# A change to a kernel

A Trainium2 kernel in Tile. Each change is traced through the code before it is run; then its result is given, and at the end why.

## The inputs

From the reference program:

~~~python
D_MODEL = 1024
BATCH = 1
SEQ = 256
DEPTH = 2
GRID_W = 64
CTX_LEN = 256
NA_HEADS = 8
HEAD_DIM = 64
NA_WIDTH = NA_HEADS * HEAD_DIM
WIN_H_MAX = 8
WIN_W = 16
QBLK_W = 16
KBLK_W = QBLK_W + WIN_W
ROPE_THETA = 100.0
HY_WIDTH = 512
HY_ORDER = 2
HY_SHORT = 3
HY_BANDS = 16
HY_EMB = 1 + 2 * HY_BANDS
HY_FILTER_HIDDEN = 64
HY_SIN_FREQ = 1.0
HY_MAX_DECAY = math.log(1e-2) / 0.3
HY_MIN_DECAY = math.log(1e-2) / 1.5
N_BRANCH = 2
IN_COLS = 3 * NA_WIDTH + (HY_ORDER + 1) * HY_WIDTH + N_BRANCH * D_MODEL
N_GROUPS = 4
EXPERTS_PER_GROUP = 8
N_EXPERTS = N_GROUPS * EXPERTS_PER_GROUP
TOP_K = 2
D_EXPERT = 256
EPS = 1e-6
F32 = jnp.float32
kernel_name = 'hybrid_natten_hyena_hmoe_block'
_drawn_inputs = setup_inputs
def setup_inputs(seed: int = 0) -> dict:
    key = jax.random.key(seed)
    ks = list(jax.random.split(key, 40))
    cnt = [0]
    def nrm(shape, scale):
        k = ks[cnt[0]]
        cnt[0] += 1
        return scale * jax.random.normal(k, shape, F32)
    D = D_MODEL
    G, E, F = N_GROUPS, EXPERTS_PER_GROUP, D_EXPERT
    return {
        'x': nrm((BATCH, SEQ, D), 1.0),
        'c': nrm((BATCH, D), 1.0),
        'ctx': nrm((BATCH, CTX_LEN, D), 1.0),
        'c_ctx': nrm((D,), 1.0),
        'ada_w': nrm((DEPTH, D, 6 * D), 0.5 * D ** -0.5),
        'ada_b': nrm((DEPTH, 6 * D), 0.02),
        'norm_mix': 1.0 + nrm((DEPTH, D), 0.05),
        'norm_ffn': 1.0 + nrm((DEPTH, D), 0.05),
        'w_in': nrm((DEPTH, D, IN_COLS), D ** -0.5),
        'q_norm': 1.0 + nrm((DEPTH, HEAD_DIM), 0.05),
        'k_norm': 1.0 + nrm((DEPTH, HEAD_DIM), 0.05),
        'rpb': nrm((DEPTH, NA_HEADS, 2 * WIN_H_MAX - 1, 2 * WIN_W - 1), 0.1),
        'short_w': nrm((DEPTH, HY_SHORT, (HY_ORDER + 1) * HY_WIDTH), 0.5),
        'short_b': nrm((DEPTH, (HY_ORDER + 1) * HY_WIDTH), 0.02),
        'flt_w1': nrm((DEPTH, HY_EMB, HY_FILTER_HIDDEN), HY_EMB ** -0.5),
        'flt_b1': nrm((DEPTH, HY_FILTER_HIDDEN), 0.1),
        'flt_w2': nrm((DEPTH, HY_FILTER_HIDDEN, HY_FILTER_HIDDEN), HY_FILTER_HIDDEN ** -0.5),
        'flt_b2': nrm((DEPTH, HY_FILTER_HIDDEN), 0.1),
        'flt_w3': nrm((DEPTH, HY_FILTER_HIDDEN, 2 * HY_ORDER * HY_WIDTH), HY_FILTER_HIDDEN ** -0.5),
        'hy_skip': nrm((DEPTH, HY_ORDER, HY_WIDTH), 1.0),
        'w_br_a': nrm((DEPTH, NA_WIDTH, D), NA_WIDTH ** -0.5),
        'w_br_b': nrm((DEPTH, HY_WIDTH, D), HY_WIDTH ** -0.5),
        'w_out': nrm((DEPTH, D, D), D ** -0.5),
        'w_group': nrm((DEPTH, D, G), D ** -0.5),
        'b_group': nrm((DEPTH, G), 0.01),
        'w_router': nrm((DEPTH, D, G * E), D ** -0.5),
        'b_router': nrm((DEPTH, G * E), 0.01),
        'moe_w1': nrm((DEPTH, G, E, D, F), D ** -0.5),
        'moe_w3': nrm((DEPTH, G, E, D, F), D ** -0.5),
        'moe_w2': nrm((DEPTH, G, E, F, D), F ** -0.5),
    }
def setup_inputs(seed=0):
    import zlib
    import numpy as np
    out = dict(_drawn_inputs(seed))
    spreads = {}
    factors = {'q_norm': 8.0,
     'k_norm': 8.0,
     'rpb': 23.03,
     'short_b': 6.476,
     'flt_b1': 5.444,
     'flt_b2': 4.581,
     'b_group': 7.448,
     'b_router': 5.667}
    for name, (base, spread) in spreads.items():
        noise = np.random.default_rng([zlib.crc32(name.encode()), seed]).standard_normal(out[name].shape)
        drawn = base * np.exp(spread * noise) if base else spread * noise
        out[name] = jnp.asarray(drawn.astype(out[name].dtype))
    for name, factor in factors.items():
        out[name] = (out[name] * factor).astype(out[name].dtype)
    return out
~~~

## The kernel

This version passes the check below. Parts that the changes do not touch are left out, as marked.

~~~python
import math
from contextlib import ExitStack
import numpy as np
import concourse.bass as bass
import concourse.tile as tile
from concourse import mybir
from concourse.bass import ds
F32 = mybir.dt.float32
F32R = mybir.dt.float32r
BF16 = mybir.dt.bfloat16
I32 = mybir.dt.int32
AF = mybir.ActivationFunctionType
ALU = mybir.AluOpType
AX = mybir.AxisListType
P = 128
D = 1024
KC = 8
NH = 8
NEG = -1.0e30
EPS = 1e-6
CAP = 64
# ... lines 22 to 44 left out
def _constants():
    cst = np.zeros((P, 720), np.float32)
# ... lines 47 to 66 left out
    tt = (t.astype(np.float32) / np.float32(255)).astype(np.float32)
# ... lines 68 to 78 left out
    dcy = np.stack([dec, decb], 0).reshape(2, P, 2, 512).transpose(1, 0, 2, 3).reshape(P, 2048).copy()
# ... lines 80 to 82 left out
    return dict(cst=cst, fmain=fmain, gtab=gtab, zt=zt, dcy=dcy, iotr=iotr)
def _pack(inp):
# ... lines 85 to 87 left out
    cc = np.zeros((P, KC, 32), np.float32)
# ... lines 89 to 110 left out
    sw = np.concatenate([f["short_w"], f["short_b"][:, None, :]], 1)
# ... lines 112 to 120 left out
    flt = np.zeros((2, 2, 64, 258 + 1024), np.float32)
# ... lines 122 to 127 left out
    flt = flt.reshape(2, P, 258 + 1024)
# ... lines 129 to 134 left out
    ws = np.clip(qc - 8, 0, 48)
# ... lines 136 to 141 left out
class Prog:
    def __init__(self, ctx, tc, a, out, dbg=None, stop=None):
        self.tc, self.nc, self.a, self.out, self.dbg, self.stop = tc, tc.nc, a, out, dbg or {}, stop
        nc = self.nc
        self.sp = ctx.enter_context(tc.tile_pool(name="slots", bufs=1))
        self.tp = ctx.enter_context(tc.tile_pool(name="tmp", bufs=1))
        self.cp = ctx.enter_context(tc.tile_pool(name="cst", bufs=1))
        self.pp = ctx.enter_context(tc.tile_pool(name="ps", bufs=1, space=bass.MemoryType.PSUM))
        self.dp = ctx.enter_context(tc.tile_pool(name="dr", bufs=1, space=bass.MemoryType.DRAM))
# ... lines 151 to 156 left out
    def S(self, k, shape, dt=F32, name="s"):
        return self.sp.tile(shape, dt, tag=f"s{k}", name=self.nm(name))
    def T4(self, shape, dt=F32, name="t4"):
        return self.tp.tile(shape, dt, tag="t4", bufs=2, name=self.nm(name))
    def T2(self, shape, dt=F32, name="t2"):
        return self.tp.tile(shape, dt, tag="t2", bufs=4, name=self.nm(name))
    def TH(self, shape, dt=F32, name="th"):
        return self.tp.tile(shape, dt, tag="th", bufs=2, name=self.nm(name))
    def M2(self, shape, dt=F32, name="m2"):
        return self.tp.tile(shape, dt, tag="m2", bufs=2, name=self.nm(name))
    def st(self, shape, tag, bufs=2, dt=F32):
        return self.cp.tile(shape, dt, tag=tag, bufs=bufs, name=self.nm(tag))
    def ps(self, tag, shape=None, dt=F32):
        banks = self.banks[tag]
        k = banks[self.pi.get(tag, 0) % len(banks)]
        self.pi[tag] = self.pi.get(tag, 0) + 1
        return self.pp.tile(shape or [P, 512], dt, tag=f"p{k}", name=self.nm("p" + tag))
    def load(self, k, ap, shape, name="w", dt=F32):
        t = self.S(k, [P, 2048], dt, name)
        self.nc.sync.dma_start(t, ap)
        if len(shape) == 3:
            return t.rearrange("p (a b) -> p a b", a=shape[1])
        if len(shape) == 4:
            return t.rearrange("p (a b c) -> p a b c", a=shape[1], b=shape[2])
        return t
    def tt(self, out, a, b, op, eng=None):
        (eng or self.nc.vector).tensor_tensor(out=out, in0=a, in1=b, op=op)
    def act(self, out, in_, func=AF.Copy, **kw):
        self.nc.scalar.activation(out, in_, func, **kw)
    def split(self, hi, lo, src, eng=None, act_hi=True):
# ... lines 187 to 199 left out
    def rsq(self, out, in_, n, shape):
        nc = self.nc
        t = self.st(shape, "rsq", 2)
        nc.vector.tensor_scalar(out=t, in0=in_, scalar1=1.0 / n, scalar2=EPS, op0=ALU.mult, op1=ALU.add)
# ... lines 204 to 208 left out
    def build(self):
        nc, a = self.nc, self.a
        self.filter_hidden()
        cst = self.cp.tile([P, 592], F32, name="cst")
        nc.sync.dma_start(cst, a["cst"][:, 0:592])
        up = self.M2([P, P], name="up")
        nc.sync.dma_start(up, a["cst"][:, 592:720])
        self.ident = cst[:, 0:128]
        self.ones = cst[:, 128:256]
        self.iota = cst[:, 256:320]
        self.cos = cst[:, 320:448].rearrange("p (q d) -> p q d", q=2)
        self.sin = cst[:, 448:576].rearrange("p (q d) -> p q d", q=2)
        self.cst = cst
        self.sums = [self.dp.tile([2 * n * P, D], F32, name=f"ybuf{n}") for n in (4, 2)]
        self.rows = [self.dp.tile([n * P, D], F32, name=f"h2d{n}") for n in (4, 2)]
        self.mh = self.cp.tile([P, 32], F32, name="mh")
        nc.vector.memset(self.mh, -0.5)
        self.ub = self.cp.tile([P, 256], BF16, name="ub")
        nc.vector.tensor_copy(self.ub[:, 0:P], cst[:, 128:256])
        nc.vector.tensor_copy(self.ub[:, P : 2 * P], up)
        self.idr = self.cp.tile([P, P], F32R, name="idr")
        nc.vector.tensor_copy(self.idr, cst[:, 0:128])
        self.cc = self.cp.tile([P, KC, 32], F32, tag="cc", name="cc")
        nc.sync.dma_start(self.cc, a["cc"].rearrange("p (k m) -> p k m", k=KC))
        self.act(self.cc, self.cc, AF.Silu)
        self.e0 = self.cp.tile([P, 32], F32, name="e0")
        nc.vector.memset(self.e0, 0.0)
        nc.vector.memset(self.e0[:, 0:1], 1.0)
        self.modd = self.dp.tile([2, 4, 2, D], F32, name="modd")
        self.CM = [self.cp.tile([P, 2, 2, KC], F32, name=f"CM{l}") for l in range(2)]
        self.AB = [self.cp.tile([P, 2, 2, KC], F32, name=f"AB{l}") for l in range(2)]
        self.nmix = self.cp.tile([P, 2, KC], F32, name="nmix")
        nc.sync.dma_start(self.nmix, a["nmix"])
        self.pend_ada = []
        for l in range(2):
            for g in range(3):
                for kc in range(KC if 3 * l + g < 4 else 0):
                    self.pend_ada.append((l, g, kc))
# ... lines 247 to 253 stand in the diff
            if self.stop and self.stop.endswith(str(l)):
                return
    def ada_step(self, slot):
        nc = self.nc
# ... lines 258 to 260 left out
        w = self.load(slot, self.a["ada"][3 * l + g, kc], [P, 2048], "ada")
        if kc == 0:
            self.ada_ps = self.ps("D")
            self.ada_md = self.M2([P, 512], name="md")
            nc.sync.dma_start(self.ada_md, self.a["adab"][l, g])
        for j in range(4):
            nc.tensor.matmul(
                self.ada_ps[32 * j : 32 * j + 32, :], self.cc[:, kc, :], w[:, 512 * j : 512 * j + 512],
# ... lines 269 to 272 left out
    def ada_sums(self, n, slots, ka):
# ... lines 274 to 280 left out
        for half in range(2):
            w = self.load(slots[half], self.a["adaj"][g - 1, j, half], [P, 4, 512], "ada")
            for k4 in range(4):
                c = self.cc[:, 4 * half + k4, 0:1]
# ... lines 285 to 289 left out
            self.ada_ps = self.ps("D")
# ... lines 291 to 294 left out
    def ada_finish(self, l, g):
# ... lines 296 to 299 left out
            pt = self.ps("D", [P, 4, P])
# ... lines 301 to 308 left out
        else:
# ... lines 310 to 314 left out
            pt = self.ps("D", [P, 4, P])
# ... lines 316 to 319 left out
                nc.vector.tensor_copy(self.CM[l][:, 2 - g, s, :].rearrange("p (j b) -> p j b", j=2),
                                      v[:, 2:4, :, s] if g == 1 else v[:, 0:2, :, s])
            for j in range(4):
# ... lines 323 to 329 stand in the diff
            self.split(wsp[:, 0], wsp[:, 1], ws[n // 2][:, :, n % 2 * P : n % 2 * P + P])
            parts.append(wsp)
        return ws, parts
    def bcast(self, l, pidx, k, ns):
        t = self.T4([P, 1, D], name="bc") if k is None else self.S(k, [P, 2, D], name="bc")
        for s in range(ns):
            self.nc.sync.dma_start(t[:, s, :], self.modd[l, pidx, s : s + 1, :].partition_broadcast(P)[:, 0, :])
        return t
    def layer(self, l):
        nc, a = self.nc, self.a
        full = l == 0
        nt = 4 if full else 2
        ns = nt // 2
        nw = nt * P
        prm = self.st([P, 176], "prm", 1)
# ... lines 345 to 351 stand in the diff
            return wslots[(wi[0] - 1) % len(wslots)]
        aring, ai = [6, 7, 8, 9, 12, 4, 5], [0]
        def aslot():
            ai[0] += 1
            return aring[(ai[0] - 1) % len(aring)]
        def wsslot():
            wsi[0] += 1
            return wss[(wsi[0] - 1) % len(wss)]
# ... lines 360 to 369 left out
        def head(tiles):
            i0, n = tiles[0], len(tiles)
            for i in tiles:
# ... lines 373 to 375 left out
                x_ = xs[i // 2][:, i % 2, :]
                if full:
                    rs = self.st([P, 1], "rs", 4)
                    ss = self.st([P, 2], "ss", 4)
                    j = self.T4([P, D], name="sqj")
                    self.act(j, x_, AF.Square, accum_out=ss[:, 0:1])
# ... lines 382 to 384 left out
                nc.vector.tensor_scalar(out=xn[i // 2][:, i % 2, :], in0=x_, scalar1=rs, scalar2=None, op0=ALU.mult)
            for kc in range(KC):
# ... lines 387 to 392 left out
                for s in range(i0 // 2, i0 // 2 + n // 2):
                    b = 2 * s - i0
                    self.act(hf[:, b : b + 2, :], pt[:, b : b + 2, :], AF.Identity,
                             scale=self.AB[l][:, 0, s, kc : kc + 1], bias=self.AB[l][:, 1, s, kc : kc + 1])
                h_, l_ = hpart(kc, i0 * P, (i0 + n) * P)
                self.split(h_, l_, hf.rearrange("p i t -> p (i t)"), act_hi=False)
        if full:
            head([0, 1, 2, 3])
# ... lines 401 to 410 stand in the diff
            else:
                wsp = self.S(wsslot(), [P, 2, KC, P], F32R, name="wsp")
                (self.wsplit if full or wsi[0] > 6 else self.split)(wsp[:, 0], wsp[:, 1], w[:, :, mt * P : mt * P + P])
# ... lines 414 to 419 left out
            x1 = self.S(12, [P, 4, 512], name="x1")
            x2 = self.S(13, [P, 4, 512], name="x2")
        else:
# ... lines 423 to 433 stand in the diff
            for i in range(nt):
                nc.tensor.transpose(tr[:, i, :], uq[:, i // 2, i % 2, :], self.ident)
            cs = slice((m % 4) * P, (m % 4) * P + P)
# ... lines 437 to 442 left out
        for c in range(6):
            if not full and c < 2:
                w = self.early[0][c]
            else:
                w = self.load(wslot(), a["win"][l, 6 + c], [P, KC, 256], "win")
            for mt in range(2):
# ... lines 449 to 452 left out
                u = self.TH([P, nw], name="u") if m < 8 else x2[:, m - 8, :]
                self.act(u, pt, AF.Identity, scale=sw[:, m, 1:2], bias=sw[:, m, 3:4])
                pv_, uv = pt.rearrange("p (s t) -> p s t", s=ns), u.rearrange("p (s t) -> p s t", s=ns)
                nc.vector.scalar_tensor_tensor(out=uv[:, :, 1:256], in0=pv_[:, :, 0:255], scalar=sw[:, m, 0:1],
                                               in1=uv[:, :, 1:256], op0=ALU.mult, op1=ALU.add)
                nc.vector.scalar_tensor_tensor(out=uv[:, :, 0:255], in0=pv_[:, :, 1:256], scalar=sw[:, m, 2:3],
                                               in1=uv[:, :, 0:255], op0=ALU.mult, op1=ALU.add)
                if m < 8:
# ... lines 461 to 470 stand in the diff
            wss[:] = [7, 8]
            wslots[:] = [4, 5]
            aring[:] = [6, 9]
# ... lines 474 to 477 left out
        def qkv():
            for c in (4, 5, 2, 3, 0, 1):
                w = self.load(wslot(), a["win"][l, c], [P, KC, 256], "win")
                ntq = nt if c < 2 else 4
                pts = [self.ps("A", [P, 256]) for i in range(ntq)]
                for half in range(2):
# ... lines 484 to 493 left out
                    yield
                for _ in range(2 if full else 0):
# ... lines 496 to 498 left out
        if full:
            ft = self.ft
        else:
            ft = self.load_ft(20)
        gshape = [P, 2, 2, 2, P]
        gt = self.S(19, gshape, F32R, name="gt") if full else self.T4(gshape, F32R, name="gt")
# ... lines 505 to 509 left out
        def conv_freq(zin, H):
# ... lines 511 to 513 left out
            for j in range(2):
                Z = []
                for s4 in (j, 2 + j):
                    pz = self.ps("B")
                    for r in range(2):
                        self.mm3(pz, (ft[:, 0, r, s4, :], ft[:, 1, r, s4, :]), (zin[:, 0, r, :], zin[:, 1, r, :]),
                                 r == 0, r == 1)
                    Z.append(pz)
# ... lines 522 to 545 left out
                pz = self.ps("C")
# ... lines 547 to 559 left out
                pz = self.ps("B", [P, 2, P])
# ... lines 561 to 571 left out
        for _ in qkv_steps:
# ... lines 573 to 598 left out
            pt = self.ps("D", [P, 4, P])
# ... lines 600 to 602 left out
        for which, raw in ((1, kraw), (0, qraw)):
            for i in range(nt if which == 0 else 4):
# ... lines 605 to 613 left out
                if i < 2:
                    c1 = self.T2([P, NH, 64], name="c1")
                    c2 = self.T2([P, NH, 64], name="c2")
# ... lines 617 to 676 left out
            pt = self.ps("D", [P, 4, P])
# ... lines 678 to 683 left out
                pv = self.ps("C", [P, 256])
# ... lines 685 to 687 left out
                    sc = [self.ps("B") for _ in range(2)]
# ... lines 689 to 732 left out
        for br in (1, 0):
            for half in range(2):
                w = self.load(wslot(), a["wbr"][l, br, half], [P, 4, 512], "wbr")
                for g2 in range(2):
                    wsp = self.S(wsslot(), [P, 2, 4, 256], F32R, name="wsp")
                    self.wsplit(wsp[:, 0], wsp[:, 1], w[:, :, g2 * 256 : g2 * 256 + 256])
                    for mm in range(2):
# ... lines 740 to 753 left out
                        if br == 0:
                            self.tt(g_, g_, sg(8 + m), ALU.add)
                            yh, yl = yy(m)
                            self.act(yh, g_, scale=0.5)
                            nc.vector.scalar_tensor_tensor(out=yl, in0=g_, scalar=0.5, in1=yh.bitcast(F32),
                                                           op0=ALU.mult, op1=ALU.subtract)
        V = nc.vector
# ... lines 761 to 772 left out
        for s in range(ns):
            self.tt(wrs[:, s], wr, self.CM[l][:, 1, s, :].unsqueeze(2).to_broadcast([P, KC, 36]), ALU.mult)
            pb = self.ps("C", [P, 36])
# ... lines 776 to 778 left out
            self.tt(wrs[:, s], wr, self.CM[l][:, 0, s, :].unsqueeze(2).to_broadcast([P, KC, 36]), ALU.mult)
        g1b = self.bcast(l, 0, 16 if full else None, ns)
        if full:
            xm = self.load_x(14, 15)
# ... lines 783 to 795 stand in the diff
                for kk in range(2):
                    yh, yl = yy(2 * k + kk)
                    self.mm3(pts[i], (yh[:, i * P : i * P + P], yl[:, i * P : i * P + P]),
                             (wsp[:, 0, kk, :], wsp[:, 1, kk, :]), 2 * k + kk == 0, 2 * k + kk == 7)
# ... lines 800 to 803 left out
            for kh in range(2):
                w = self.load(wslot(), a["wout"][l, half, kh], [P, 4, 512], "wout")
                for k2 in range(2):
                    wsp = self.S(wsslot(), [P, 2, 2, 512], F32R, name="wsp")
                    self.wsplit(wsp[:, 0], wsp[:, 1], w[:, 2 * k2 : 2 * k2 + 2, :])
                    wsps.append(wsp)
                    for i in range(0 if half else nt):
                        mms(i, 2 * kh + k2, wsp)
            for i in range(nt):
                for k in range(4 if half else 0):
                    mms(i, k, wsps[k])
                x_ = xm[i // 2][:, i % 2, hs]
                xg = self.T2([P, 512], name="xg")
                self.tt(xg, pts[i], g1b[:, i // 2, hs], ALU.mult)
                self.tt(x_, x_, xg, ALU.add)
                pt = self.ps("B", [P, 4, P])
                for k4 in range(4):
                    nc.tensor.transpose(pt[:, k4, :], x_[:, k4 * P : k4 * P + P], self.ident)
                xt = self.T2([P, 4, P], name="xmT")
                self.act(xt, pt)
                pl = self.ps("C", [P, 36])
# ... lines 825 to 828 left out
                else:
                    V.tensor_copy(lg[:, i, :], pl)
                self.act(xg, x_, AF.Square, accum_out=ssq[i][:, half : half + 1])
        for i in range(nt):
            self.tap("xm", xm[i // 2][:, i % 2, :], (l, i))
        if self.stop == f"merge{l}":
            return
        self.moe(l, nt, ns, xm, ssq, rtr, lg, bb)
    def load_x(self, *slots):
        xs = []
        for j, k in enumerate(slots):
# ... lines 840 to 842 left out
            xs.append(t)
        return xs
    def load_ft(self, k):
        ft = self.S(k, [P, 2, 2, 4, P], F32R, name="ft")
        self.nc.gpsimd.dma_start(ft, self.a["fmain"].rearrange("p (x r k q) -> p x r k q", x=2, r=2, k=4))
        return ft
    def sin_reduced(self, dst, src):
        nc = self.nc
        t = self.T2([P, 256], name="sr")
        c1, c2 = 6.28125, 2.0 * math.pi - 6.28125
# ... lines 853 to 855 left out
        nc.vector.scalar_tensor_tensor(out=src, in0=t, scalar=-c2, in1=src, op0=ALU.mult, op1=ALU.add)
        nc.vector.tensor_scalar(out=src, in0=src, scalar1=math.pi, scalar2=-math.pi, op0=ALU.min, op1=ALU.max)
        self.act(dst, src, AF.Sin)
# ... lines 859 to 866 stand in the diff
        for l in range(2):
            sc = fl[:, 896 * l : 896 * l + 896]
            nc.sync.dma_start(sc[:, 0:258], a["flt"][l, :, 0:258])
            hid = []
            for n in range(2):
                ph = self.ps("B", [P, 256])
                lhs = sc[0:33, 0:128] if n == 0 else sc[0:64, 128:256]
                nc.tensor.matmul(ph, lhs, zt[0:33, :] if n == 0 else hid[0][0:64, :], start=True, stop=True)
                ar = self.TH([P, 256], name="ar")
                nc.vector.tensor_scalar(out=ar, in0=ph, scalar1=sc[:, 256 + n : 257 + n], scalar2=None, op0=ALU.add)
# ... lines 877 to 897 stand in the diff
        for r in range(2):
            hfb = []
            for d in range(2):
                ph = self.ps(pB)
                hf = slice(64 * d, 64 * d + 64)
                nc.tensor.matmul(ph, hid[hf, r * P : r * P + P], w3[hf, o * 512 : o * 512 + 512], start=True, stop=True)
                hx = self.T2([P, 512], name="hx")
                self.tt(hx, ph, dcy[:, d, r, :], ALU.mult)
                hfb.append(hx)
            for q, op in ((0, ALU.add), (1, ALU.subtract)):
# ... lines 908 to 910 left out
            ab = self.TH([P, 512], name="ab")
# ... lines 912 to 915 left out
            abs_.append(ab)
            nc.tensor.matmul(pn, self.ones, ab, start=r == 0, stop=r == 1)
        sk = skb[:, o * 512 : o * 512 + 512]
        nc.vector.scalar_tensor_tensor(out=sk, in0=pn, scalar=EPS, in1=sk, op0=ALU.add, op1=ALU.mult)
        pcn = self.ps(pC, [P, 4])
        for cm in range(4):
# ... lines 922 to 930 stand in the diff
                pz = self.ps(pA)
                for r in range(2):
                    self.mm3(pz, (ft[:, 0, r, 2 * q + j, :], ft[:, 1, r, 2 * q + j, :]),
# ... lines 934 to 939 left out
    def moe(self, l, nt, ns, xm, ssq, rtr, lg, bb):
        nc, a = self.nc, self.a
        full = l == 0
        sy0, sy1 = (17, 18) if full else (10, 13)
        if full:
            sc2b = self.bcast(l, 2, sy0, ns)
            sh2b = self.bcast(l, 1, sy1, ns)
        else:
            b2 = self.S(sy0, [P, 2, D], name="bc")
            for s in range(2):
                nc.sync.dma_start(b2[:, s, :], self.modd[l, 2 - s, 0:1, :].partition_broadcast(P)[:, 0, :])
            sc2b, sh2b = b2[:, 0:1, :], b2[:, 1:2, :]
        rss = []
        for i in range(nt):
            self.tt(ssq[i][:, 0:1], ssq[i][:, 0:1], ssq[i][:, 1:2], ALU.add)
            rs = self.st([P, 1], "rs", 4)
            self.rsq(rs, ssq[i][:, 0:1], D, [P, 1])
            rss.append(rs)
            nc.vector.scalar_tensor_tensor(out=lg[:, i, :], in0=lg[:, i, :], scalar=rs, in1=bb[:, i // 2, :],
                                           op0=ALU.mult, op1=ALU.add)
        V = nc.vector
# ... lines 961 to 970 left out
        def first_max(src, w, tag):
            mx = st3(1, "m" + tag)
            V.tensor_reduce(out=mx, in_=src, axis=AX.X, op=ALU.max)
            oh = st3(w, "o" + tag)
            self.tt(oh, src, mx.to_broadcast([P, nt, w]), ALU.is_equal)
            rv = st3(w, "r" + tag)
            self.tt(rv, oh, self.rev[:, 0:w].unsqueeze(1).to_broadcast([P, nt, w]), ALU.mult)
            m2 = st3(1, "n" + tag)
            V.tensor_reduce(out=m2, in_=rv, axis=AX.X, op=ALU.max)
            self.tt(oh, rv, m2.to_broadcast([P, nt, w]), ALU.is_equal)
            return oh, mx
        rev = scr[:, 1168:1200] if full else scr[:, 712:744]
        V.tensor_scalar(out=rev, in0=iot[:, 0:32], scalar1=-1.0, scalar2=64.0, op0=ALU.mult, op1=ALU.add)
# ... lines 984 to 986 left out
        V.tensor_scalar(out=pen, in0=goh, scalar1=-NEG, scalar2=NEG, op0=ALU.mult, op1=ALU.add)
        em = st3(32, "em")
        self.tt(em.rearrange("p i (g e) -> p i g e", g=4), el.rearrange("p i (g e) -> p i g e", g=4),
                pen.unsqueeze(3).to_broadcast([P, nt, 4, 8]), ALU.add)
        o1, m1 = first_max(em, 32, "a")
        V.scalar_tensor_tensor(out=em, in0=o1, scalar=2.0 * NEG, in1=em, op0=ALU.mult, op1=ALU.add)
        o2, m2 = first_max(em, 32, "b")
        sel = st3(32, "sel")
        selb = self.cp.tile([P, 4, 32], BF16, tag="selb", bufs=1, name=self.nm("selb"))
        self.tt(selb[:, 0:nt, :], o1, o2, ALU.add)
        self.tt(sel, o1, o2, ALU.add)
# ... lines 998 to 1007 stand in the diff
            for j in range(i + 1):
                nc.tensor.matmul(pq[:, i, :], up_b if j == i else ones_b, selb[:, j, :], start=j == 0, stop=j == i)
# ... lines 1010 to 1026 stand in the diff
        xts = (1, 17) if full else (1, 0)
        def onehot(q):
            pq = self.T2([P, nt, 4, CAP], BF16, name="pq")
# ... lines 1030 to 1057 stand in the diff
            z["xg"] = xg = self.S(xgs[q % 2], [P, 2, D], name="xg")
            if q < 2:
                nc.gpsimd.memset(xg, 0.0)
            for j in range(2):
# ... lines 1062 to 1069 stand in the diff
        self.act(ge, ge, AF.Exp)
        gp = st3(1, "gp")
        V.tensor_reduce(out=gp, in_=ge, axis=AX.X, op=ALU.add)
        V.reciprocal(gp, gp)
        ex = st3(1, "ex")
        self.tt(ex, m2, m1, ALU.subtract)
        self.act(ex, ex, AF.Exp)
        dn = st3(1, "dn")
        V.tensor_scalar(out=dn, in0=ex, scalar1=1.0, scalar2=None, op0=ALU.add)
        V.reciprocal(dn, dn)
        w1_ = st3(1, "w1")
        self.tt(w1_, gp, dn, ALU.mult)
        w2_ = st3(1, "w2")
        self.tt(w2_, w1_, ex, ALU.mult)
        cw = st3(32, "cw")
        c2 = st3(32, "c2")
# ... lines 1086 to 1097 stand in the diff
        cwd = self.dp.tile([P, nt, NEXP], F32, name=self.nm("cwd"))
        nc.sync.dma_start(posd, pos[:, 0:nt, :])
        nc.sync.dma_start(cwd, cw)
        pc = self.ps("C", [P, 32])
        for i in range(nt):
            nc.tensor.matmul(pc, ones_b, selb[:, i, :], start=i == 0, stop=i == nt - 1)
        mxc = self.st([P, 1], "mxc", 1)
        V.tensor_reduce(out=mxc, in_=pc, axis=AX.X, op=ALU.max)
        mi = self.cp.tile([P, 1], I32, tag="mi", bufs=1, name=self.nm("mi"))
        V.tensor_scalar(out=mxc, in0=mxc, scalar1=-1.0, scalar2=None, op0=ALU.add)
        V.tensor_copy(mi, mxc)
# ... lines 1109 to 1117 stand in the diff
            for j in range(2):
                for kp in range(2):
                    px = self.ps("G", [P, 4, P])
                    for k4 in range(4):
# ... lines 1122 to 1125 left out
        def spread(q):
            z = quads[q]
            z["PT"] = []
            for j in range(2):
                d = self.st([P, 2 * nt], "dt", 2)
                V.tensor_scalar(out=d, in0=self.cst[:, 576 : 576 + 2 * nt], scalar1=-1.0, scalar2=z["w4"][:, 0, j : j + 1],
                                op0=ALU.mult, op1=ALU.add)
                t = self.T2([P, 4, P], F32R, name="PT")
                self.tt(t.rearrange("p i (b s) -> p (i b) s", b=2)[:, 0 : 2 * nt, :], d.unsqueeze(2).to_broadcast([P, 2 * nt, CAP]),
                        iot.unsqueeze(1).to_broadcast([P, 2 * nt, CAP]), ALU.is_equal)
                z["PT"].append(t)
        def scatter(Y, gi, j):
            nc.gpsimd.indirect_dma_start(out=ybuf[:, :], out_offset=bass.IndirectOffsetOnAxis(ap=gi[:, 1, j : j + 1], axis=0),
                                         in_=Y, in_offset=None, bounds_check=2 * nt * P - 1, oob_is_err=False)
        def collect():
# ... lines 1141 to 1144 left out
            for i in range(nt):
                yt = [self.T4([P, D], name="yt") for _ in range(2)] if i % 2 or not full else [yr[:, 0, :], yr[:, 1, :]]
                for k in range(2):
                    nc.gpsimd.dma_start(yt[k], ybuf[(k * nt + i) * P : (k * nt + i) * P + P, :])
                ya, x_ = yt[0], xm[i // 2][:, i % 2, :]
                self.tt(ya, ya, yt[1], ALU.add, nc.gpsimd)
                self.tt(ya, ya, g2[:, i // 2, :], ALU.mult)
                self.tt(x_, x_, ya, ALU.add)
        ssn = [self.st([P, 2], "ss", 4) for _ in range(nt if full else 0)]
        rsn = [self.st([P, 1], "rs", 4) for _ in range(nt if full else 0)]
        def residual(i, half, y, q=8):
            hs = slice(half * 512, half * 512 + 512)
            x_, g_ = xm[i // 2][:, i % 2, hs], g2[:, i // 2, hs]
            if not full:
                ya = self.M2([P, 512], name="xg")
                self.tt(ya, y, g_, ALU.mult)
                self.tt(x_, x_, ya, ALU.add)
                return
            if i > 1 and (q == 7 or y is None):
                if not rest:
                    rest.append(self.S(21, [P, 2, D], name="rest"))
                ya = rest[0][:, i % 2, hs]
            else:
                ya = (self.T4 if half else self.M2)([P, 512], name="xg")
            if y is not None:
                self.tt(ya, y, g_, ALU.mult)
            if q != 7 or i < 2:
                self.tt(x_, x_, ya, ALU.add)
            if q > 6 and (i < 2 or y is None):
                self.act(ya, x_, AF.Square, accum_out=ssn[i][:, half : half + 1])
                if half:
# ... lines 1176 to 1187 stand in the diff
            for i in range(nt):
                for hs in (slice(0, 512), slice(512, D)):
                    nc.sync.dma_start(self.out[0, i * P : i * P + P, hs], xm[0][:, i, hs])
        self.xres, self.rsn = xm, rsn
        self.residual = residual
    def hidden(self, pa, cws):
        nc = self.nc
        sl = self.TH([P, 256], name="sl")
        self.act(sl, pa[:, 0:256], AF.Silu)
        hd = self.TH([P, 256], name="hd")
        nc.vector.scalar_tensor_tensor(out=hd, in0=sl, scalar=cws, in1=pa[:, 256:512], op0=ALU.mult, op1=ALU.mult)
        ptt = self.ps("X", [P, 2, P])
# ... lines 1200 to 1204 left out
    def first_round(self, l, nt, quads, parts, ys):
        nc, a = self.nc, self.a
        prepare, pull, turn, spread, scatter, collect, residual = parts
        full = l == 0
# ... lines 1209 to 1215 stand in the diff
            ring = [15, 18, 11, 13, 16, 21, 2, 3, 17, 19, 4, 5, 6, 7, 8, 9]
        nr = len(ring)
        def fetch():
            while ri[0] < 96 and (ri[0] < nr or order[ri[0] - nr] in done):
                (e, k), s = order[ri[0]], ring[ri[0] % nr]
                ri[0] += 1
                if full or ri[0] < 95:
                    wt[(e, k)] = self.load(s, a["wexp"][l, e, k], [P, 4, 512] if k < 2 else [P, 2, D], "we")
                    continue
                wt[(e, k)] = self.S(s, [P, 2, D], name="we")
                for half in range(2 if ri[0] == 96 else 0):
                    for x in (e - 1, e):
                        hs = slice(half * 512, half * 512 + 512)
                        nc.sync.dma_start(wt[(x, k)][:, :, hs], a["wexp"][l, x, k].rearrange("p (f n) -> p f n", f=2)[:, :, hs])
        def w13(p, xT, fill):
            pa = self.ps("W")
            j = p % 2
            for kc in range(KC):
                for e in range(2):
                    cs = slice((2 * j + e) * CAP, (2 * j + e) * CAP + CAP)
                    nc.tensor.matmul(pa[64 * e : 64 * e + 64, :], xT[:, kc, cs], wt[(2 * p + e, kc // 4)][:, kc % 4, :],
                                     start=kc == 0, stop=kc == KC - 1)
                if kc % 4 == 3:
                    done.update([(2 * p, kc // 4), (2 * p + 1, kc // 4)])
# ... lines 1240 to 1243 left out
        def w2(p, hdT, out):
            def unit(half):
                py = self.ps("W")
                hs = slice(half * 512, half * 512 + 512)
                for fc in range(2):
                    for e in range(2):
                        nc.tensor.matmul(py[64 * e : 64 * e + 64, :], hdT[:, fc, 64 * e : 64 * e + 64],
                                         wt[(2 * p + e, 2)][:, fc, hs], start=fc == 0, stop=fc == 1)
                out(half, hs, py)
                if half:
                    done.update([(2 * p, 2), (2 * p + 1, 2)])
                    fetch()
            return [lambda: unit(0), lambda: unit(1)]
        def to_rows(gi, j):
            Y = self.T4([P, D], name="Y")
            def out(half, hs, py):
                self.act(Y[:, hs], py)
                if half:
                    scatter(Y, gi, j)
            return out
        def to_parts(Y):
            return lambda half, hs, py: self.split(Y[:, 0, hs], Y[:, 1, hs], py)
        def combine(q):
            Ys, PT = quads[q]["Y"], quads[q]["PT"]
# ... lines 1268 to 1270 left out
            def unit(m, i, half):
                pc = self.ps("G" if q == 6 or m % 4 > 1 else "Q")
                hs = slice(half * 512, half * 512 + 512)
# ... lines 1274 to 1316 left out
    def overflow(self, l, nt, iv, posd, cwd, hd2, add, slots):
        nc, a, V = self.nc, self.a, self.nc.vector
# ... lines 1319 to 1329 left out
        pp_ = self.ps("D", [CAP, 4, P], F32R)
        ip = self.ps("C", [CAP, 2])
# ... lines 1332 to 1340 left out
        V.tensor_scalar(out=cs[:, 2:3], in0=cs[:, 0:1], scalar1=0.0, scalar2=float(1 << 20), op0=ALU.is_equal, op1=ALU.mult)
        V.scalar_tensor_tensor(out=cs[:, 2:3], in0=cs[:, 0:1], scalar=-1.0, in1=cs[:, 2:3], op0=ALU.add, op1=ALU.add)
        gi = self.st([CAP, 1], "ogi", 1, I32)
# ... lines 1344 to 1354 left out
        pa = self.ps("B", [CAP, 512])
# ... lines 1356 to 1363 left out
        V.scalar_tensor_tensor(out=hd, in0=sl, scalar=cs[:, 1:2], in1=pa[:, 256:512], op0=ALU.mult, op1=ALU.mult)
        ptt = self.ps("D", [P, 2, CAP])
# ... lines 1366 to 1369 left out
        for half in range(2):
            py = self.ps("B", [CAP, 512])
# ... lines 1372 to 1380 left out
                pc = self.ps("C")
# ... lines 1382 to 1401 left out
~~~

## The check

Each version is built for the chip and then run in the instruction-level simulator with its race detector on. The run must end, and the outputs must be finite and agree with the reference within bounds. A version can fail by a data race, a semaphore race, a deadlock, NaN or inf, wrong values, a read of memory that it has not written, or a refusal by the build. The simulator fills memory that was never written with NaN and refuses most reads of bytes that still belong to an earlier tile. Tile gives a tile its slot at its first write; tiles of one tag take their slots in the order in which the code first writes them, while other ready work may be reordered; a deadlock over slots is found when the kernel is built. The race detector takes semaphore waits and drains, with what follows from them, as order. Queue order serves between TensorE's matmuls and transposes, except in the row-tile case below; on another engine it does not order a compute instruction's write after an earlier compute instruction's read, whatever the distance. It also counts as data races, when nothing orders them, two engines on one PSUM bank and 32-partition quadrant, reads included; two matmuls from different row tiles of one tiling mode into one bank and quadrant; and two Pool instructions in which different Q7 cores both read or both write the same 16 partitions, the cores being counted from each operand's start partition. A wait on an engine's compute instruction covers its earlier compute instructions. Most reads of SBUF or PSUM bytes last written under another tensor's name are refused, padding included.

## Change 1, to the kernel above

~~~diff
--- before.py
+++ after.py
@@ -247,7 +247,7 @@
         self.ada_ps = None
         for s in (4, 5):
             self.ada_step(s)
-        self.fin = self.filter_load(0, 14, 16, 15, self.T4([P, D], name="skb"))
+        self.filter_load(14, 16, 15)
         self.xres = self.load_x(20, 21)
         for l in range(2):
             self.layer(l)
@@ -323,7 +323,7 @@
                 pidx = 2 * (g - 1) + j // 2
                 nc.sync.dma_start(self.modd[l, pidx, :, (j % 2) * 512 : (j % 2) * 512 + 512], md[32 * j : 32 * j + 2, :])
     def early_win(self):
-        ws = [self.load(4 + c, self.a["win"][1, 6 + c], [P, KC, 256], "win") for c in range(2)]
+        ws = [self.load((16, 18)[c], self.a["win"][1, 6 + c], [P, KC, 256], "win") for c in range(2)]
         parts = []
         for n in range(2):
             wsp = self.S((12, 11)[n], [P, 2, KC, P], F32R, name="wsp")
@@ -345,7 +345,7 @@
         nc.sync.dma_start(prm, a["prm"][l])
         wslots = [4, 5, 6]
         early = [] if full else list(self.early[1])
-        wi, wsi = [0 if full else 2], [0]
+        wi, wsi = [0], [0]
         wss = [7, 8, 9]
         def wslot():
             wi[0] += 1
@@ -401,10 +401,8 @@
         else:
             head([0, 1])
         if full:
-            for _ in self.filter(0, 0, self.hid0, self.fin, (17, 19), 12, "B", "B", "C"):
-                pass
+            self.filter(0, 0, (17, 19), 12, "B", "B", "C")
             self.ft = self.fin[2]
-            nc.sync.dma_start(self.hidd[1], self.hid1)
         def proj_T(w, mt):
             if early:
                 wsp = early.pop(0)
@@ -423,11 +421,11 @@
             x12 = self.S(12, [P, 2, 1024], name="x12")
             x1 = x12[:, 0].rearrange("p (i c) -> p i c", i=2)
             x2 = x12[:, 1].rearrange("p (m t) -> p m t", m=4)
-        aring[:] = [21, 14, 16, 18, 17, 19, 20]
+        aring[:] = [21]
         sw = prm[:, 128:176].rearrange("p (m k) -> p m k", m=12)
         for o in range(1 if full else 2):
             self.tt(sw[:, 4 + 4 * o : 8 + 4 * o, :], sw[:, 4 + 4 * o : 8 + 4 * o, :],
-                    self.rn[:, o, :].unsqueeze(2).to_broadcast([P, 4, 4]), ALU.mult)
+                    self.rn[l][:, o, :].unsqueeze(2).to_broadcast([P, 4, 4]), ALU.mult)
         def by_parity(m, u):
             tr = self.ps("A", [P, nt, P])
             uq = u.rearrange("p (s q r) -> p s r q", s=ns, r=2)
@@ -461,10 +459,13 @@
                     late.append((m, u))
             for _ in range(2 if full else 0):
                 self.ada_step(aslot())
-            if c == 0 and full:
-                for _ in self.filter(0, 1, self.hid0, self.fin, (17, 19), 20, "B", "B", "C"):
-                    pass
-                self.tt(sw[:, 8:12, :], sw[:, 8:12, :], self.rn[:, 1, :].unsqueeze(2).to_broadcast([P, 4, 4]), ALU.mult)
+            if c < 3 and full:
+                self.filter(*((0, 1), (1, 0), (1, 1))[c], (17, 19), 20, "B", "B", "C")
+                if c == 0:
+                    self.skip_load(1)
+                    self.tt(sw[:, 8:12, :], sw[:, 8:12, :], self.rn[0][:, 1, :].unsqueeze(2).to_broadcast([P, 4, 4]), ALU.mult)
+                if c == 2:
+                    aring[:] = [14, 16, 18, 17, 19, 20, 21]
             if c == 2 and not full:
                 head([2, 3])
         if full:
@@ -783,13 +784,6 @@
         else:
             xm = self.xres
         ssq = [self.st([P, 2], "ss", 4) for i in range(nt)]
-        if full:
-            hid = self.st([P, 256], "cc", 1)
-            nc.sync.dma_start(hid, self.hidd[1])
-            fin = self.filter_load(1, 12, 11, 19, self.T4([P, D], name="skb"))
-            for _ in self.filter(1, 0, hid, fin, (20, 13), 10, "B", "B", "D"):
-                pass
-            self.filt = lambda: self.filter(1, 1, hid, fin, (20, 13), 10, "B", "B", "D")
         for half in range(2):
             hs = slice(half * 512, half * 512 + 512)
             def mms(i, k, wsp):
@@ -859,8 +853,8 @@
     def filter_hidden(self):
         nc, a = self.nc, self.a
         self.Hd = self.dp.tile([2, 2, P, 2048], F32, name="Hd")
-        self.hidd = self.dp.tile([2, P, 256], F32, name="hidd")
-        self.rn = self.cp.tile([P, 2, 4], F32, name="rn")
+        self.rn = [self.cp.tile([P, 2, 4], F32, name=f"rn{l}") for l in range(2)]
+        self.hid = []
         fl = self.S(18, [P, 2048], name="fl")
         zt = fl[0:64, 1792:2048]
         nc.sync.dma_start(zt, a["zt"])
@@ -877,21 +871,25 @@
                 hd = sc[:, 384 + 256 * n : 640 + 256 * n]
                 self.sin_reduced(hd, ar)
                 hid.append(hd)
-            if l == 0:
-                self.hid0 = hid[1]
-            else:
-                self.hid1 = hid[1]
-    def filter_load(self, l, sw3, sdc, sft, skb):
+            self.hid.append(hid[1])
+    def filter_load(self, sw3, sdc, sft):
         nc, a = self.nc, self.a
-        w3 = self.S(sw3, [P, 1024], name="w3")
-        nc.sync.dma_start(w3, a["flt"][l, :, 258:1282])
+        w3 = self.S(sw3, [P, 2, 1024], name="w3")
+        skb = []
+        nc.sync.dma_start(w3[:, 0, :], a["flt"][0, :, 258:1282])
         dcy = self.load(sdc, a["dcy"], [P, 2, 2, 512], "dcy")
         ft = self.load_ft(sft)
-        nc.sync.dma_start(skb, a["skip"][l].partition_broadcast(P)[:, 0, :])
-        return w3, dcy, ft, skb
-    def filter(self, l, o, hid, fin, sdd, kH, pA, pB, pC):
+        nc.sync.dma_start(w3[:, 1, :], a["flt"][1, :, 258:1282])
+        self.fin = w3, dcy, ft, skb
+        self.skip_load(0)
+    def skip_load(self, l):
+        skb = self.T4([P, D], name="skb")
+        self.nc.sync.dma_start(skb, self.a["skip"][l].partition_broadcast(P)[:, 0, :])
+        self.fin[3].append(skb)
+    def filter(self, l, o, sdd, kH, pA, pB, pC):
         nc = self.nc
-        w3, dcy, ft, skb = fin
+        w3, dcy, ft, skb = self.fin
+        w3, skb, hid, rn = w3[:, l, :], skb[l], self.hid[l], self.rn[l]
         sd = [self.S(k, [P, 2, 2, 512], F32R, name="sd") for k in sdd]
         pn = self.ps(pC)
         abs_ = []
@@ -922,9 +920,8 @@
             for r in range(2):
                 nc.tensor.matmul(pcn[:, cm : cm + 1], abs_[r][:, cm * P : cm * P + P], self.ones[:, 0:1],
                                  start=r == 0, stop=r == 1)
-        nc.vector.tensor_scalar(out=self.rn[:, o, :], in0=pcn, scalar1=EPS, scalar2=None, op0=ALU.add)
-        nc.vector.reciprocal(self.rn[:, o, :], self.rn[:, o, :])
-        yield
+        nc.vector.tensor_scalar(out=rn[:, o, :], in0=pcn, scalar1=EPS, scalar2=None, op0=ALU.add)
+        nc.vector.reciprocal(rn[:, o, :], rn[:, o, :])
         H = self.S(kH, [P, 2, 2, 512], name="H")
         for q in (1, 0):
             for j in range(2):
@@ -998,10 +995,10 @@
         ones_b, up_b = self.ub[:, 0:128], self.ub[:, 128:256]
         self.wv = rtr[:, 1200:1584] if full else rtr[:, 1072:1264]
         self.wv = self.wv.bitcast(BF16)
-        vc = self.wv[:, 0 : nt * 96].rearrange("p (i e v) -> p i e v", i=nt, v=3)
+        wv = self.wv.rearrange("p (i e v) -> p i e v", i=nt, v=6)
         for i in range(nt):
-            V.tensor_copy(vc[:, i, :, 0], self.cst[:, 584:585].to_broadcast([P, 32]))
-            V.tensor_copy(vc[:, i, :, 1], self.cst[:, 576 + 2 * i : 577 + 2 * i].to_broadcast([P, 32]))
+            V.tensor_copy(wv[:, i, :, 0], self.cst[:, 584:585].to_broadcast([P, 32]))
+            V.tensor_copy(wv[:, i, :, 1], self.cst[:, 576 + 2 * i : 577 + 2 * i].to_broadcast([P, 32]))
         pos = self.st([P, 4, 32], "prm", 1)
         pq = self.ps("C", [P, nt, 32])
         for i in range(nt):
@@ -1010,17 +1007,16 @@
         V.scalar_tensor_tensor(out=pos[:, 0:nt, :], in0=pq, scalar=1.0, in1=sel, op0=ALU.add, op1=ALU.mult)
         hd2 = self.rows[l]
         for i in range(nt):
-            for half in range(2):
-                hs = slice(half * 512, half * 512 + 512)
-                h2 = self.TH([P, 512], name="h2")
-                nc.vector.scalar_tensor_tensor(out=h2, in0=xm[i // 2][:, i % 2, hs], scalar=rss[i],
-                                               in1=sc2b[:, i // 2, hs], op0=ALU.mult, op1=ALU.mult)
-                eng = nc.gpsimd if i >= nt - 2 else None
-                self.tt(h2, h2, sh2b[:, i // 2, hs], ALU.add, eng)
-                nc.scalar.dma_start(hd2[i * P : i * P + P, hs], h2)
-        wv = self.wv.rearrange("p (x i e v) -> p x i e v", x=2, i=nt, v=3)
-        vi, vw = wv[:, 0], wv[:, 1]
-        V.tensor_scalar(out=vi[:, :, :, 2], in0=o2, scalar1=float(nt * P), scalar2=None, op0=ALU.mult)
+            x_, sc_ = xm[i // 2][:, i % 2, :], sc2b[:, i // 2, :]
+            h2 = sc_ if full and i == 1 else self.T4([P, D], name="h2")
+            if i < nt - 1:
+                V.scalar_tensor_tensor(out=h2, in0=x_, scalar=rss[i], in1=sc_, op0=ALU.mult, op1=ALU.mult)
+            else:
+                self.act(h2, x_, scale=rss[i])
+                self.tt(h2, h2, sc_, ALU.mult, nc.gpsimd)
+            self.tt(h2, h2, sh2b[:, i // 2, :], ALU.add, nc.gpsimd)
+            nc.scalar.dma_start(hd2[i * P : i * P + P, :], h2)
+        V.tensor_scalar(out=wv[:, :, :, 2], in0=o2, scalar1=float(nt * P), scalar2=None, op0=ALU.mult)
         ybuf = self.sums[l]
         BIG = float(1 << 20)
         xgs = (2, 3) if full else (12, 10)
@@ -1030,28 +1026,25 @@
             self.tt(pq, pos[:, 0:nt, 4 * q : 4 * q + 4].unsqueeze(3).to_broadcast([P, nt, 4, CAP]),
                     iot.unsqueeze(1).unsqueeze(1).to_broadcast([P, nt, 4, CAP]), ALU.is_equal)
             return pq.rearrange("p i e s -> p i (e s)")
-        def learn(q, pqf, v):
-            ip = self.ps("C", [P, 2, 3])
+        def learn(q, pqf, v0, v1):
+            ip = self.ps("C", [P, 2, v1 - v0])
             for j in range(2):
                 for e in range(2):
                     x = 2 * j + e
                     for i in range(nt):
                         nc.tensor.matmul(ip[64 * e : 64 * e + 64, j, :], pqf[:, i, CAP * x : CAP * x + CAP],
-                                         v[:, i, 4 * q + x, :], start=i == 0, stop=i == nt - 1)
+                                         wv[:, i, 4 * q + x, v0:v1], start=i == 0, stop=i == nt - 1)
             return ip
-        def index(q):
-            pqf = onehot(q)
-            ip = learn(q, pqf, vi)
+        def index(z, ip):
             w4 = self.st([P, 3, 2], "w4", 4)
             V.tensor_reduce(out=w4[:, 0], in_=ip[:, :, 0:2], axis=AX.X, op=ALU.add)
-            V.tensor_reduce(out=w4[:, 1], in_=ip, axis=AX.X, op=ALU.add)
+            V.tensor_reduce(out=w4[:, 1], in_=ip[:, :, 0:3], axis=AX.X, op=ALU.add)
             V.tensor_scalar(out=w4[:, 2], in0=w4[:, 0], scalar1=0.0, scalar2=BIG, op0=ALU.is_equal, op1=ALU.mult)
             gi = self.st([P, 2, 2], "gi", 8, I32)
             V.scalar_tensor_tensor(out=gi, in0=w4[:, 0:2], scalar=-1.0, in1=w4[:, 2].unsqueeze(1).to_broadcast([P, 2, 2]),
                                    op0=ALU.add, op1=ALU.add)
-            return dict(w4=w4, gi=gi, pqf=pqf)
-        def weights(q, z):
-            ip = learn(q, z["pqf"], vw)
+            z.update(w4=w4, gi=gi)
+        def weights(z, ip):
             z["cw"] = self.st([P, 2], "cws", 6)
             V.tensor_reduce(out=z["cw"], in_=ip, axis=AX.X, op=ALU.add)
         def pull(q, z):
@@ -1062,8 +1055,10 @@
                 nc.gpsimd.indirect_dma_start(out=xg[:, j, :], out_offset=None, in_=hd2[:, :],
                                              in_offset=bass.IndirectOffsetOnAxis(ap=z["gi"][:, 0, j : j + 1], axis=0),
                                              bounds_check=nt * P - 1, oob_is_err=False)
-        quads = [index(0), index(1)]
+        quads, first = [{}, {}], []
         for q in range(2):
+            first.append(onehot(q))
+            index(quads[q], learn(q, first[q], 0, 3))
             pull(q, quads[q])
         ge = st3(4, "ge")
         self.tt(ge, gl, gmx.to_broadcast(B3), ALU.subtract)
@@ -1086,12 +1081,12 @@
         self.tt(cw, o1, w1_.to_broadcast([P, nt, 32]), ALU.mult)
         self.tt(c2, o2, w2_.to_broadcast([P, nt, 32]), ALU.mult)
         self.tt(cw, cw, c2, ALU.add)
-        V.tensor_copy(vw[:, :, :, 0], cw)
-        self.tt(c2, cw, vw[:, :, :, 0], ALU.subtract)
-        V.tensor_copy(vw[:, :, :, 1], c2)
-        self.tt(vw[:, :, :, 2], c2, vw[:, :, :, 1], ALU.subtract)
+        V.tensor_copy(wv[:, :, :, 3], cw)
+        self.tt(c2, cw, wv[:, :, :, 3], ALU.subtract)
+        V.tensor_copy(wv[:, :, :, 4], c2)
+        self.tt(wv[:, :, :, 5], c2, wv[:, :, :, 4], ALU.subtract)
         for q in range(2):
-            weights(q, quads[q])
+            weights(quads[q], learn(q, first[q], 3, 6))
         self.tap("pos", pos, l)
         self.tap("cw", cw, l)
         posd = self.dp.tile([P, nt, NEXP], F32, name=self.nm("posd"))
@@ -1109,9 +1104,10 @@
         V.tensor_scalar(out=mi, in0=mi, scalar1=6, scalar2=None, op0=ALU.arith_shift_right)
         g2 = self.bcast(l, 3, 0, ns) if full else None
         def prepare(q):
-            z = index(q)
-            weights(q, z)
-            quads.append(z)
+            quads.append({})
+            ip = learn(q, onehot(q), 0, 6)
+            index(quads[q], ip)
+            weights(quads[q], ip[:, :, 3:6])
         def turn(q):
             z = quads[q]
             xT = self.S(xts[q % 2], [P, KC, 256], name="xT")
@@ -1176,12 +1172,9 @@
                     self.tt(ssn[i][:, 0:1], ssn[i][:, 0:1], ssn[i][:, 1:2], ALU.add)
                     self.rsq(rsn[i], ssn[i][:, 0:1], D, [P, 1])
         rest = []
-        if full:
-            for _ in self.filt():
-                pass
+        rounds = nc.values_load(mi[0:1, 0:1], min_val=0, max_val=nt * P // CAP - 1)
         prepare(2)
         self.first_round(l, nt, quads, (prepare, pull, turn, spread, scatter, collect, residual), (xgs, xts))
-        rounds = nc.values_load(mi[0:1, 0:1], min_val=0, max_val=nt * P // CAP - 1)
         with self.tc.If(rounds > 0), self.tc.For_i(0, rounds * NEXP, 1) as iv:
             self.overflow(l, nt, iv, posd, cwd, hd2, residual, (17, 18, 20) if full else (7, 9, 15))
         if not full:
@@ -1209,7 +1202,7 @@
         wt, done, ri = {}, set(), [0]
         if full:
             order = [(e + d, k) for e in range(0, NEXP, 2) for k in range(3) for d in range(2)]
-            ring = [4, 5, 6, 7, 8, 9, 16, 18, 20, 13, 10, 12, 11, 19]
+            ring = [10, 11, 12, 13, 19, 20, 4, 5, 6, 7, 8, 9, 16, 18]
         else:
             order = [(e, k) for e in range(NEXP) for k in range(3)]
             order[84:] = [(e, k) for e in range(28, 32) for k in range(2)] + [(e, 2) for e in range(28, 32)]
~~~

### Trace

**Step 1. Hunks in order.**
- build: `self.filter_load(14, 16, 15)` sets `self.fin` itself. Slots s14, s16, s15 and one `t4` tile.
- early_win: the two `win` tiles of layer 1 move from s4, s5 to s16, s18. The `wsp` tiles stay in s12, s11.
- layer: `wi` starts at 0, so layer 1 takes s4 first.
- filter(0,0) becomes a plain call, and the `hidd` spill goes.
- `aring` becomes `[21]`; `rn` is indexed by layer.
- c loop: filters (0,1), (1,0), (1,1) run at c=0, 1, 2, with `skip_load(1)` at c=0.
- merge: the layer-1 filter block is removed.
- filter_hidden, filter_load, skip_load, filter: `hid` and `rn` become lists, w3 is [P,2,1024], and the `yield` goes.
- moe: `wv` layout (i, e, 6), h2 through T4, ScalarE and Pool, `learn` with v0:v1.
- `values_load` moves before first_round, and `self.filt` goes.
- first_round: the layer-0 weight ring is reordered.

**Step 2. Filter inputs.** Does every name exist before its first read? `self.hid` receives `hid[1]` per layer: fl columns 640:896 for layer 0 and 1536:1792 for layer 1, both in s18. `zt` begins at 1792, so nothing overlaps. `w3[:, l, :]` is filled by one DMA per half, 2048 floats in all, which is 8 KiB like the other slot tiles. `skb[0]` is appended in filter_load. `skb[1]` is appended at c=0 after filter(0,1), and filter(1,0) at c=1 is its first reader. `rn[1]` is written by filters (1,0) and (1,1) before layer 1 multiplies by `self.rn[l]`. With the printed `yield` removed the plain calls run the body; lines 934 to 939 are left out, so another yield cannot be excluded from the print.

**Step 3. Slots during the c loop.** Is s18, s14 or s16 taken while the filters still read it? At c=0, 1 and 2 `self.ada_step(aslot())` gets s21, since `aring` is `[21]`. The x tile of s21 belongs to head, and merge reloads x with `load_x(14, 15)`. `aring[:] = [14, 16, 18, 17, 19, 20, 21]` comes after filter(1,1), when hid, w3, dcy, sd and H have had their last printed readers. H in s20 is rewritten at c=1 and c=2, after its earlier readers in program order. `skb[0]` holds one `t4` slot through filter(0,1), leaving the other for `sqj`. No cycle shows here.

**Step 4. wv layout.** Full: 4·32·6 = 768 bf16, or 384 words, exactly 1200:1584. Layer 1: 2·32·6 = 384 bf16, or 192 words, exactly 1072:1264. `learn(q, first[q], 0, 3)` reads columns 0, 1 and 2, written by the two copies and by the `o2` line. Columns 3, 4 and 5 are written before `learn(..., 3, 6)`. `prepare` reads all six, after both. In `learn`, each (j, e) group ends before the next one starts in that bank and quadrants, so a cleared written-bit hurts no open sum. Arithmetic is unchanged: columns 0+1 give the row, 0+1+2 the scatter row, and 3+4+5 the weight.

**Step 5. h2.** Full, i=0: T4, VectorE. i=1: `h2 = sc_`, which is sc2b[:, 0]. It overwrites the scale in place, elementwise, and i=0 has already been issued; Tile orders that write after the i=0 read. i=2 uses sc2b[:, 1]. i=3: ScalarE multiplies by `rss[3]`, then Pool multiplies by sc2b[:, 1]. All operands are in SBUF, so Pool touches no PSUM. The Pool chain stays on equal partitions. Layer 1: i=0 on VectorE, i=1 on ScalarE, neither overwriting sc2b. The products are equal up to rounding.

**Step 6. The early loads against the ring.** Layer 0 loads 96 weight tiles over 14 slots. Load r goes to ring[r % 14]: r=0 is s10, r=13 is s18, r=48 is s4 (48 % 14 = 6). At the end r=82 is s16 (expert 26, k=2), r=83 is s18 (expert 27, k=2), r=84 is s10, r=85 is s11, r=86 is s12, and r=95 is s9. So s16 and s18 come free after the pair-13 `w2`, and s11 and s12 during pair 14. Within the ring the new choice fits.

**Step 7. Who else takes s18 before layer 1 reads it?** The call of `early_win` is in left-out lines. Layer 1 executes `early = ... list(self.early[1])` near its start, so the call lies in layer 0. The end of moe is printed from the For_i on with no such call: after the loop come the output stores for layer 1, `self.xres, self.rsn = xm, rsn` and `self.residual = residual`. The ring tail frees exactly s16, s18, s11 and s12, which suggests a call inside first_round, but it is not printed.

Then comes `self.overflow(l, nt, iv, posd, cwd, hd2, residual, (17, 18, 20) if full else (7, 9, 15))`. This argument list is not altered. Slot 18 is named there for layer 0. The tiles made from `slots` are in lines 1319 to 1363, partly left out, but integers named `slots` are otherwise slot numbers for `self.S`.

The new `win` tile for c=1 is `ws[1]` in s18. `early_win` splits only `ws[n // 2]` for n=0, 1, which is `ws[0]`. So `ws[1]` is first read in layer 1 at c=1, through `w = self.early[0][c]` and the split in proj_T. That is after the overflow block in code.

The order over tag s18 is then: `win` written in first_round, the overflow tile first written inside If/For_i, `win` read in layer 1. The tag has `bufs=1`. The overflow tile needs `win` released, which needs the layer-1 split. That split stands behind a block which is scheduled as one unit and cannot be interleaved with outside instructions. Unless the split can be scheduled ahead of the block, neither can go first. With s4 and s5 the overflow trio 17, 18, 20 was disjoint from the early tiles.

**Step 8. Does the untaken branch help?** Slots are assigned when the kernel is built, whatever `rounds` is, so a branch that never runs still asks for s18. Could the split be lifted ahead of the If? It depends only on `ws[1]` and a `wss` slot, but it stands after the whole conditional in the trace. That a scheduler handling blocks as units does not lift it is assumed.

**Step 9. Remaining places.** `values_load` reads `mi` after `V.tensor_copy(mi, mxc)` and the shift, as before. In layer 1 `wslot()` gives s4 at c=2, a layer-0 ring slot whose last weights are done. `cc` loses its second tile under that tag, which removes a wait and adds none.

**Step 10. Weighing.** Filters, `wv` and h2 trace clean. One fault stands: `ws[1]` in s18 is live across the layer-0 overflow block, which asks for s18. It would be met at build as a slot deadlock. The uncertainty is the unseen call of `early_win`, the unseen use of `slots`, and whether the split can be lifted ahead of the If. The forecast is a deadlock over slot 18.

Verdict before the run: it deadlocks (chance of passing: 30 in 100).

### Result

The version passed the check. It also gave the right result on a Trainium2 chip.

## Why change 1 passed

A near version deadlocked:

~~~text
DeadlockException: Deadlock detected!
Tile sqj_42_236 (needed by I-237, InstActivation from kernel.py::185) is waiting for a slot of tag 't4' of pool 'tmp' (bufs=2); all of that tag's slots are held by skb_20_164, skb_21_165.
Tile ada_103_513 (needed by I-514, InstDMACopy from kernel.py::176) is waiting for a slot of tag 's21' of pool 'slots' (bufs=1); all of that tag's slots are held by x_25_177.
Tile wsp_137_665 (needed by I-666, InstActivation from kernel.py::185) is waiting for a slot of tag 's7' of pool 'slots' (bufs=1); all of that tag's slots are held by wsp_96_440.
[cut]
~~~

From that version to this one:

~~~diff
--- before.py
+++ after.py
@@ -248,5 +248,5 @@
         for s in (4, 5):
             self.ada_step(s)
-        self.fin = self.filter_load(14, 16, 15)
+        self.filter_load(14, 16, 15)
         self.xres = self.load_x(20, 21)
         for l in range(2):
@@ -463,4 +463,5 @@
                 self.filter(*((0, 1), (1, 0), (1, 1))[c], (17, 19), 20, "B", "B", "C")
                 if c == 0:
+                    self.skip_load(1)
                     self.tt(sw[:, 8:12, :], sw[:, 8:12, :], self.rn[0][:, 1, :].unsqueeze(2).to_broadcast([P, 4, 4]), ALU.mult)
                 if c == 2:
@@ -875,13 +876,15 @@
         nc, a = self.nc, self.a
         w3 = self.S(sw3, [P, 2, 1024], name="w3")
-        skb = [self.T4([P, D], name="skb") for l in range(2)]
+        skb = []
         nc.sync.dma_start(w3[:, 0, :], a["flt"][0, :, 258:1282])
         dcy = self.load(sdc, a["dcy"], [P, 2, 2, 512], "dcy")
         ft = self.load_ft(sft)
-        for l in range(2):
-            if l:
-                nc.sync.dma_start(w3[:, 1, :], a["flt"][1, :, 258:1282])
-            nc.sync.dma_start(skb[l], a["skip"][l].partition_broadcast(P)[:, 0, :])
-        return w3, dcy, ft, skb
+        nc.sync.dma_start(w3[:, 1, :], a["flt"][1, :, 258:1282])
+        self.fin = w3, dcy, ft, skb
+        self.skip_load(0)
+    def skip_load(self, l):
+        skb = self.T4([P, D], name="skb")
+        self.nc.sync.dma_start(skb, self.a["skip"][l].partition_broadcast(P)[:, 0, :])
+        self.fin[3].append(skb)
     def filter(self, l, o, sdd, kH, pA, pB, pC):
         nc = self.nc
~~~

The place that decides is tag `t4` with `bufs=2`. In layer 0 `head` needs a slot, once per tile, for `j = self.T4([P, D], name="sqj")`, and the filters that read `skb` come later in the code.

The near version had `skb = [self.T4([P, D], name="skb") for l in range(2)]` and loaded both before `head`. Its message says this outright: `sqj_42_236` waits for `t4`, and both slots are held by `skb_20_164` and `skb_21_165`. The layer-1 one is released only after filter(1,1) at c=2. The waits for s21 (held by `x_25_177`, which `head` reads) and s7 are likely consequences.

In this version `filter_load` calls only `self.skip_load(0)`, so one slot stays free for the `sqj` tiles. `self.skip_load(1)` stands at c=0, after filter(0,1), the last printed reader of `skb[0]`, and ahead of filter(1,0) at c=1. By then `head([0, 1, 2, 3])` is done in code order. `self.fin` is set before `skip_load(0)` appends to `self.fin[3]`, so each filter finds its entry.

The deciding rule, from the check's text and the message, is that a slot is taken at first write and held until the last access. The chip result was also right.

The trace in hindsight. Step 7 went wrong. It quoted `(17, 18, 20) if full else (7, 9, 15)` and concluded that an overflow tile in s18 follows the early `win` tile while that one is live. Three premises were assumed: that `early_win` is called in `first_round`, that `overflow` takes s18 from `slots`, and that the split of `ws[1]` cannot go ahead of the If. The first two are not printed but hold in the lines left out, and the pass refutes the cycle; it is the third that fails, since other ready work may be reordered.

The support offered was also miscounted. "The ring tail frees exactly s16, s18, s11 and s12" is false: load 84 is ring[0], so s10 is last filled with expert 28, k=0, and comes free with s11. Loads 87 and 88 put s13 and s19 in the last fills too, so the match proved nothing about the call. Step 8 rested on step 7.

Step 3 named the deciding fact, one `t4` slot left for `sqj`, but did not ask who frees a slot for `skip_load(1)`: the last `sqj` tile of `head` does, and `head` precedes the call. Step 10 left this out, and its one standing fault and its forecast of a deadlock over slot 18 fall with step 7.

To carry over. When a tile's load is hoisted or its life lengthened under a tag with few slots, count the tiles of that tag already written and still awaiting a reader when the next one is first written; if they fill the tag's slots, check that at least one of them has its last reader ahead of it, or a last reader that depends on nothing behind it and so may be reordered ahead.
